# A change to a kernel

A Trainium2 kernel in Tile. Each change is traced through the code before it is run; then its result is given, and at the end why.

## The inputs

From the reference program:

~~~python
D_MODEL = 1024
BATCH = 1
SEQ = 1024
DEPTH = 1
N_HEADS = 8
QK_NOPE_DIM = 64
QK_ROPE_DIM = 32
V_HEAD_DIM = 64
Q_LORA_RANK = 384
KV_LORA_RANK = 256
ROPE_THETA = 10000.0
Q_BLOCK = 128
SSM_CHANNELS = D_MODEL // 2
SSM_GROUP = 16
SSM_GROUPS = SSM_CHANNELS // SSM_GROUP
SSM_STATE = 64
SSM_DIRS = 2
DT_MIN = 1e-3
DT_MAX = 1e-1
FFN_HIDDEN = ((8 * D_MODEL // 3 + 255) // 256) * 256
N_BRANCHES = 2
EPS = 1e-6
SPLITS = [Q_LORA_RANK, Q_LORA_RANK + KV_LORA_RANK, Q_LORA_RANK + KV_LORA_RANK + QK_ROPE_DIM, Q_LORA_RANK + KV_LORA_RANK + QK_ROPE_DIM + SSM_CHANNELS]
IN_COLS = Q_LORA_RANK + KV_LORA_RANK + QK_ROPE_DIM + SSM_CHANNELS + N_BRANCHES * D_MODEL
kernel_name = 'hybrid_mla_s5_sandwich_adaln_block'
_first_inputs = setup_inputs
_narrow_inputs = setup_inputs
~~~

The reference program's inputs, by name, type and shape:

~~~text
x: float32 [1, 1024, 1024]
c: float32 [1, 1024]
positions: int32 [1, 1024]
w_ada: float32 [1, 1024, 6144]
b_ada: float32 [1, 6144]
g_pre_mix: float32 [1, 1024]
g_post_mix: float32 [1, 1024]
g_pre_ffn: float32 [1, 1024]
g_post_ffn: float32 [1, 1024]
w_in: float32 [1, 1024, 3232]
g_q_norm: float32 [1, 384]
g_kv_norm: float32 [1, 256]
w_uq: float32 [1, 384, 768]
w_uk: float32 [1, 256, 512]
w_uv: float32 [1, 256, 512]
w_attn_out: float32 [1, 512, 1024]
ssm_lambda_re: float32 [1, 2, 32, 64]
ssm_lambda_im: float32 [1, 2, 32, 64]
ssm_log_dt: float32 [1, 2, 32]
ssm_b_re: float32 [1, 2, 32, 64, 16]
ssm_b_im: float32 [1, 2, 32, 64, 16]
ssm_c_re: float32 [1, 2, 32, 16, 64]
ssm_c_im: float32 [1, 2, 32, 16, 64]
ssm_d: float32 [1, 512]
w_glu: float32 [1, 512, 2048]
w_mix_out: float32 [1, 1024, 1024]
w_ffn_in: float32 [1, 1024, 5632]
w_ffn_out: float32 [1, 2816, 1024]
~~~

## The kernel

This version passes the check below. Parts that the changes do not touch are left out, as marked.

~~~python
import math
from contextlib import ExitStack
import numpy as np
import concourse.bass as bass
import concourse.tile as tile
from concourse import mybir
F32 = mybir.dt.float32
F32R = mybir.dt.float32r
I32 = mybir.dt.int32
AF = mybir.ActivationFunctionType
ALU = mybir.AluOpType
PSUM = bass.MemoryType.PSUM
DRAM = bass.MemoryType.DRAM
P = 128
S = 1024
D = 1024
KD = D // P
HF = 512
NH = 8
EPS = 1e-6
SCALE = (64 + 32) ** -0.5
MAGIC = 12582912.0
TWO_PI = 2.0 * math.pi
PI_F = 3.1415925
NJ = 8
NG = 32
GB = 4
NBLK = NG // GB
FGROUPS = [4, 4, 4, 4, 3, 3]
KEEP0, ADA0, ADAN = 2, 18, 2
def _split_const(v, bits):
    m, e = math.frexp(v)
    hi = math.ldexp(math.floor(m * (1 << bits)), e - bits)
    return hi, v - hi
# ... lines 35 to 37 left out
LN2_HI, LN2_LO = 0.693359375, -2.12194440e-4
class Ops:
    def __init__(self, nc, eng=None):
        self.nc = nc
        self.eng = eng or nc.vector
    def tt(self, o, a, b, op):
        return self.eng.tensor_tensor(o, a, b, op=op)
    def ts(self, o, a, s1, op0, s2=None, op1=None):
        if s2 is None:
            return self.nc.vector.tensor_scalar(o, a, s1, None, op0=op0)
        return self.nc.vector.tensor_scalar(o, a, s1, s2, op0=op0, op1=op1)
    def stt(self, o, a, s, b, op0, op1):
        return self.nc.vector.scalar_tensor_tensor(o, a, s, b, op0=op0, op1=op1)
    def cmul(self, ore, oim, are, aim, bre, bim, t1, t2, t3, t4, conj_b=False):
        tt = self.tt
        tt(t1, are, bre, ALU.mult)
        tt(t2, aim, bim, ALU.mult)
        tt(t3, are, bim, ALU.mult)
        tt(t4, aim, bre, ALU.mult)
        if conj_b:
            tt(ore, t1, t2, ALU.add)
            tt(oim, t4, t3, ALU.subtract)
        else:
            tt(ore, t1, t2, ALU.subtract)
            tt(oim, t4, t3, ALU.add)
def _body(tc, a, out, tap=lambda *x: None):
    nc = tc.nc
    V, A_, PE, G, SY = nc.vector, nc.scalar, nc.tensor, nc.gpsimd, nc.sync
    ops = Ops(nc)
    tt, ts, stt, cmul = ops.tt, ops.ts, ops.stt, ops.cmul
    pops = Ops(nc, nc.gpsimd)
    es = ExitStack()
    def pool(name, bufs=1, space=None, side=None, stack=None):
        kw = {}
        if space is not None:
            kw["space"] = space
        if side is not None:
            kw["side"] = side
        return (stack or es).enter_context(tc.tile_pool(name=name, bufs=bufs, **kw))
    dram = pool("dram", space=DRAM)
    const = pool("const")
    udram = dram.tile([NJ, 512, P], F32, name="udram")
    ydram = dram.tile([P, NG * P], F32, name="ydram")
    kdram = dram.tile([NG, 16, 240], F32, name="kdram")
    pdram = dram.tile([6, P, S], F32, name="pdram")
    gdram = dram.tile([16, P, S], F32, name="gdram")
    rdram = dram.tile([2, 16, S], F32, name="rdram")
    cst = const.tile([P, 147], F32, name="cst")
# ... lines 86 to 91 left out
    ones = const.tile([P, P], F32, name="ones")
    V.memset(ones, 1.0)
    hpi = const.tile([P, 1], F32, name="hpi")
    V.memset(hpi, math.pi / 2)
    vecs = const.tile([P, 85], F32, name="vecs")
# ... lines 97 to 99 left out
    g_pre2, g_post2 = vecs[:, 64:72], vecs[:, 72:80]
    g_q, g_kv = vecs[:, 80:83], vecs[:, 83:85]
    ada = const.tile([P, 48], F32, name="ada")
    sil = const.tile([P, D], F32, name="sil")
    pending = []
    def later(dst, src):
        pending.append((dst, src))
    def flush():
        while pending:
            A_.dma_start(*pending.pop(0))
    class WStream:
        def __init__(self, wp, tiles, cap, bufs, tag="w"):
            self.wp, self.tiles, self.cap, self.bufs, self.tag = wp, tiles, cap, bufs, tag
            self.raw, self.spl, self.keep = {}, {}, {}
            self.nd = self.ns = self.ng = 0
        def _new(self, kind, dt, b):
            return self.wp.tile([P, self.cap], dt, name=self.tag + kind, tag=self.tag + kind, bufs=b)
        def load(self, n=1):
            for _ in range(n):
                if self.nd < len(self.tiles):
                    src, w = self.tiles[self.nd]
                    t = self._new("raw", F32, self.bufs[0])[:, 0:w]
                    SY.dma_start(t, src)
                    self.raw[self.nd] = t
                    self.nd += 1
        def split(self, n=1):
            for _ in range(n):
                if self.ns < len(self.tiles):
                    if self.nd <= self.ns:
                        self.load()
                    i = self.ns
                    w = self.tiles[i][1]
                    t = self.raw.pop(i)
                    if i in self.keep:
                        hi, lo = (self.keep[i].tile([P, w], F32R, name=f"{self.tag}{n}{i}") for n in ("hi", "lo"))
                    else:
                        hi = self._new("hi", F32R, self.bufs[1])[:, 0:w]
                        lo = self._new("lo", F32R, self.bufs[1])[:, 0:w]
                    A_.copy(hi, t)
                    tt(lo, t, hi.bitcast(F32), ALU.subtract)
                    self.spl[i] = (hi, lo)
                    self.ns += 1
        def get(self, ahead=1, more=2):
            i = self.ng
            self.ng += 1
            if self.ns <= i + ahead:
                self.split(i + ahead + 1 - self.ns)
            self.load(max(0, self.ns + more - self.nd))
            return self.spl.pop(i)
    def mm3(ps, w, rhi, rlo, k, first, last):
        whi, wlo = w
        c = slice(k * P, (k + 1) * P)
        PE.matmul(ps, whi[:, c], rhi, start=first, stop=False)
        PE.matmul(ps, whi[:, c], rlo, start=False, stop=False)
        PE.matmul(ps, wlo[:, c], rhi, start=False, stop=last)
    def reduce_angle(q, x):
        for sc in (8192.0, 1.0):
            ts(q, x, 1.0 / (TWO_PI * sc), ALU.mult)
            ts(q, q, MAGIC, ALU.add)
            ts(q, q, MAGIC, ALU.subtract)
            for cc in (C1, C2, C3):
                stt(x, q, -cc * sc, x, ALU.mult, ALU.add)
        ts(x, x, PI_F, ALU.min, -PI_F, ALU.max)
    def sincos(x, q, s, c):
        A_.activation(s, x, AF.Sin)
        A_.activation(q, x, AF.Abs)
        A_.activation(c, q, AF.Sin, scale=-1.0, bias=hpi)
    def exp_acc(pl, o, x, n):
        k = pl.tile([P, n], F32, name="ex_k", tag="ex_k")
        r = pl.tile([P, n], F32, name="ex_r", tag="ex_r")
        q = pl.tile([P, n], F32, name="ex_q", tag="ex_q")
        ki = pl.tile([P, n], I32, name="ex_i", tag="ex_i")
# ... lines 172 to 183 left out
        tt(o, q, ki.bitcast(F32), ALU.mult)
    def norm_sums(ps, src, first=True, last=True):
        w = src.shape[1] // P
        for j in range(w):
            PE.matmul(ps[:, j:j + 1], src[:, j * P:(j + 1) * P], ones[:, 0:1], start=first and j == 0,
                      stop=last and j == w - 1)
    def norm_rstd(ps, n, w):
        q, y, t = (const.tile([P, NJ], F32, name=f"nq{i}", tag=f"nq{i}", bufs=2)[:, 0:w] for i in range(3))
        ts(q, ps[:, 0:w], 1.0 / n, ALU.mult, EPS, ALU.add)
        V.tensor_copy(t, q.bitcast(I32))
        ts(t, t, -0.5, ALU.mult, 1597463007.0, ALU.add)
        V.tensor_copy(y.bitcast(I32), t)
        for _ in range(3):
            tt(t, y, y, ALU.mult)
            tt(t, t, q, ALU.mult)
            ts(t, t, -0.5, ALU.mult, 1.5, ALU.add)
            tt(y, y, t, ALU.mult)
        return y
    def norm_spread(ps, y, d):
        w = y.shape[1]
        tt(d.rearrange("p (j c) -> p j c", c=P), ident.unsqueeze(1).to_broadcast([P, w, P]),
           y.unsqueeze(2).to_broadcast([P, w, P]), ALU.mult)
        PE.matmul(ps, ones, d, start=True, stop=True)
# ... lines 207 to 211 left out
    hhi = hp.tile([P, KD, S], F32R, name="hhi")
    hlo = hp.tile([P, KD, S], F32R, name="hlo")
# ... lines 214 to 216 left out
    def ps_mm():
        return psp.tile([P, HF], F32, name="mm", tag="mm")
    def ps_s5():
        return psp.tile([P, HF], F32, name="s5", tag="s5")
    starts = [sum(FGROUPS[:i]) for i in range(len(FGROUPS) + 1)]
    last = len(FGROUPS) - 1
    units = []
    for g, n in enumerate(FGROUPS):
        for hs in ((0,), (1,)) if g in (0, last) else ((0, 1),):
            units += [("in", p, hs) for p in range(starts[g], starts[g + 1])] + [("out", g, hs)]
    def uq_w(i):
        return a["wuq"][i], 3 * P
    def glu_w(m):
        return [(a["wglu"][2 * m + i], 4 * P) for i in range(2)]
    wl = [(a["win"][i], KD * P) for i in range(26)]
    wl += [uq_w(i) for i in range(4)] + [(a["wuk"][i], 2 * P) for i in range(4)] + [(a["wuv"], 2 * HF)]
    wl += glu_w(0) + [uq_w(4), uq_w(6)] + glu_w(1) + [uq_w(5), uq_w(7)]
    for m in range(2, KD):
        wl += glu_w(m)
    wl += [(a["wao"][m], KD * P) for m in range(4)]
    mix0 = len(wl)
    wl += [(a["wmix"][m], KD * P) for m in range(KD)] + [(a["wmix"][m], KD * P) for m in range(KEEP0)]
    for kind, i, hs in units:
        if kind == "in":
            wl += [(a["wfi"][2 * i], KD * P), (a["wfi"][2 * i + 1], KD * P)]
        else:
            wl += [(a["wfo"][m, :, starts[i] * P:starts[i + 1] * P], FGROUPS[i] * P) for m in range(KD)]
    win = WStream(wp, wl, D, (2, 3))
    tw_r = s5c.tile([P, NG, NJ], F32, name="tw_r")
    tw_i = s5c.tile([P, NG, NJ], F32, name="tw_i")
    tm_r = s5c.tile([P, NG, NJ], F32, name="tm_r")
    tm_i = s5c.tile([P, NG, NJ], F32, name="tm_i")
    ea_r = s5c.tile([P, NG, 8], F32, name="ea_r")
    ea_i = s5c.tile([P, NG, 8], F32, name="ea_i")
    eb_r = s5c.tile([P, NG, 16], F32, name="eb_r")
    eb_i = s5c.tile([P, NG, 16], F32, name="eb_i")
    r8 = s5c.tile([P, NG], F32, name="r8")
    fk_r = s5c.tile([P, NG], F32, name="fk_r")
    fk_i = s5c.tile([P, NG], F32, name="fk_i")
    dd = s5c.tile([P, NBLK, 16], F32, name="dd")
    def s5_tables(tp, sp):
        N = NG
        def new(nm, shape=None):
            return tp.tile(shape or [P, N], F32, name=nm)
# ... lines 261 to 288 left out
        tt(fi, u1, den, ALU.mult)
        def cm(o, x, y, conj_b=False):
            pops.cmul(o[0], o[1], x[0], x[1], y[0], y[1], u1, u2, u3, u4, conj_b)
        def pair(nm):
            return new(nm + "r"), new(nm + "i")
        a2, a4, e2, e4, e8, om, fm = (pair(n) for n in ("a2", "a4", "e2", "e4", "e8", "om", "fm"))
# ... lines 295 to 314 left out
        def bc(z, n):
            return z.unsqueeze(1).to_broadcast([P, n, N])
# ... lines 317 to 326 left out
        def bg(z, n):
            return z.unsqueeze(2).to_broadcast([P, N, n])
        big = [new(f"wb{i}", [P, N, 8]) for i in range(4)]
        G.tensor_scalar(e8[1], e8[1], sgn_dir, None, op0=ALU.mult)
# ... lines 331 to 343 left out
    def rope_tables(tp):
        t = tp.tile([P, D], F32, name="nr", tag="nr")
        pi, ang, q, s, c = (t[:, i * P:(i + 1) * P] for i in range(5))
        pi = pi.bitcast(I32)
        SY.dma_start(pi, a["pos"])
        V.tensor_copy(ang, pi)
        ts(ang, ang, invf, ALU.mult)
        reduce_angle(q, ang)
        yield
        sincos(ang, q, s, c)
        for i, x in enumerate((c, s)):
            A_.dma_start(rdram[i].rearrange("f (j c) -> j f c", c=P), x)
    def ada_tile(pl, i):
        t = pl.tile([P, D], F32, name="wada", tag="wada", bufs=5)
        SY.dma_start(t, a["wada"][i])
        return t
    def ada_reduce(pl, t, i):
        V.scalar_tensor_tensor(t, t, 1.0, sil, op0=ALU.mult, op1=ALU.mult, accum_out=ada[:, i:i + 1])
        tt(ada[:, i:i + 1], ada[:, i:i + 1], b_ada[:, i:i + 1], ALU.add)
    with ExitStack() as p0:
        xp = pool("xp", stack=p0)
        x2 = pool("x2", bufs=1, stack=p0)
        tp = pool("s5t", stack=p0)
        SY.dma_start(sil, a["c"].partition_broadcast(P))
        sp = tp.tile([P, 96], F32, name="sp")
        SY.dma_start(sp, a["s5a"])
        SY.dma_start(dd, a["s5d"])
        xT = xp.tile([P, KD, S], F32, name="xT")
        for k in range(KD):
            SY.dma_start(xT[:, k, :], a["xT"][k])
        rs = xp.tile([P, S], F32, name="rs")
        pr = ps_s5()
        for k in range(KD):
            sq = x2.tile([P, S], F32, name="sq", tag="wada", bufs=5)
# ... lines 378 to 386 left out
        gsc = xp.tile([P, KD], F32, name="gsc")
        def cond(k):
            t8, t0 = nxt.pop(0)
            ada_reduce(x2, t8, 8 + k)
            ada_reduce(x2, t0, k)
            stt(gsc[:, k:k + 1], ada[:, 8 + k:9 + k], 1.0, g_pre[:, k:k + 1], ALU.add, ALU.mult)
        uw = []
        for k in range(2):
            uw.append(win.get(0, 0))
            cond(k)
            if k == 0:
                win.load(1)
            nxt.append((ada_tile(x2, 10 + k), ada_tile(x2, 2 + k)))
            if k == 0:
                win.load(1)
        uw.append(win.get(0, 0))
        win.load(1)
        rc = norm_rstd(pr, D, NJ)
        for h in range(2):
            ps = ps_s5()
            norm_spread(ps, rc[:, 4 * h:4 * h + 4], x2.tile([P, HF], F32, name="dg", tag="dg", bufs=2))
            A_.copy(rs[:, h * HF:(h + 1) * HF], ps)
        win.keep[3] = x2
        uw.append(win.get(0, 0))
        ups = [[f() for _ in range(2)] for f in (ps_mm, ps_mm, ps_s5, ps_s5)]
        def h_prep(k):
            tt(xT[:, k, :], xT[:, k, :], rs, ALU.mult)
            A_.activation(xT[:, k, :], xT[:, k, :], AF.Identity, scale=gsc[:, k:k + 1], bias=ada[:, k:k + 1])
            A_.copy(hhi[:, k, :], xT[:, k, :])
        h_prep(0)
        for k in range(KD):
            if k + 1 < KD:
# ... lines 419 to 421 left out
                if k + 4 < KD:
                    nxt.append((ada_tile(x2, 12 + k), ada_tile(x2, 4 + k)))
            if k == 4 or k == 5:
                win.load(1)
            tt(hlo[:, k, :], xT[:, k, :], hhi[:, k, :].bitcast(F32), ALU.subtract)
# ... lines 427 to 436 left out
    def u_out(m, ps):
        for h in range(2):
            t = ev.tile([P, HF], F32, name="ev", tag="ev")
            A_.copy(t, ps[h])
            A_.dma_start(udram[4 * h:4 * h + 4, m * P:(m + 1) * P, :].rearrange("j q c -> q j c"),
                         t.rearrange("q (j c) -> q j c", c=P))
    st = {}
    def s5_load(b):
        if b < NBLK:
            t = s5b.tile([P, 256], F32, name="sbp", tag="sbp", bufs=3)
            SY.dma_start(t, a["s5b"][:, b, :])
            st[b] = dict(sb=t)
    def tmp(shape, tag):
        t = s5b.tile([P, 512], F32, name=tag, tag=tag)
        return t.rearrange("p (a b c) -> p a b c", b=shape[0], c=shape[1]) if shape else t
    def pw_b(t, b):
        return t[:, b * GB:(b + 1) * GB, :].unsqueeze(3).to_broadcast([P, GB, NJ, 16])
    def par_b(t, i):
        return t[:, i * 64:(i + 1) * 64].rearrange("p (g h) -> p g h", h=16)
    def b4(z):
        return z.unsqueeze(2).to_broadcast([P, GB, NJ, 16])
    def s5_A(b):
# ... lines 459 to 463 left out
        er = s5b.tile([P, GB, P], F32, name="er", tag="er", bufs=2)
        ei = s5b.tile([P, GB, P], F32, name="ei", tag="ei", bufs=2)
        tm = [tmp((8, 16), f"t{i}") for i in range(4)]
        gs = slice(b * GB, (b + 1) * GB)
        def ea(t):
            return t[:, gs, :].unsqueeze(3).to_broadcast([P, GB, 8, 16])
        def eb(t):
            return t[:, gs, :].unsqueeze(2).to_broadcast([P, GB, 8, 16])
# ... lines 472 to 474 left out
    def s5_T(b):
        q = st[b]
        w = []
        for i, v in enumerate(q["v"]):
# ... lines 479 to 481 left out
            t = s5b.tile([P, 514], F32, name=f"w{i}", tag=f"w{i}")[:, 0:512]
# ... lines 483 to 485 left out
        u = s5b.tile([P, 512], F32, name="u", tag="u", bufs=3)
        SY.dma_start(u, udram.rearrange("j (h g) c -> (j h) (g c)", g=NG)[:, b * 512:(b + 1) * 512])
        q["u"] = u
        r = s5b.tile([P, GB, P], F32, name="r", tag="r")
# ... lines 490 to 494 left out
    def s5_X(b):
        q = st[b]
        q["x"] = []
        for i in range(2):
            ps = ps_s5()
            for g in range(GB):
                c = slice(g * P, (g + 1) * P)
                PE.matmul(ps[:, c], q["w"][i][:, c], q["u"][:, c], start=True, stop=True)
            q["x"].append(ps)
    def s5_S(b):
        q = st[b]
        er, ei = (t.rearrange("p g c -> p (g c)") for t in q["e"])
        z = [s5b.tile([P, 512], F32, name=f"z{i}", tag=f"z{i}") for i in range(2)]
# ... lines 508 to 511 left out
        for i in range(2):
            t = s5b.tile([P, 514], F32, name=f"s{i}", tag=f"w{i}")
# ... lines 514 to 519 left out
        g = [s5b.tile([P, 512], F32, name=f"g{i}", tag=f"g{i}", bufs=2) for i in range(2)]
# ... lines 521 to 523 left out
    def s5_M(b):
        q = st[b]
        tm = [tmp((NJ, 16), f"t{i}") for i in range(4)]
        mr = s5b.tile([P, GB, NJ, 16], F32, name="mr", tag="mr")
        mi = s5b.tile([P, GB, NJ, 16], F32, name="mi", tag="mi")
# ... lines 529 to 539 left out
        bp = [s5b.tile([P, GB + 1, 16], F32, name=f"bp{i}", tag=f"bp{i}") for i in range(2)]
        for t in bp:
            V.memset(t[:, GB, :], 0.0)
        tm = [s5b.tile([P, GB, 16], F32, name=f"tb{i}", tag=f"tb{i}") for i in range(4)]
        def fb(t):
            return t[:, gs].unsqueeze(2).to_broadcast([P, GB, 16])
        cmul(bp[0][:, 0:GB, :], bp[1][:, 0:GB, :], fb(fk_r), fb(fk_i), par_b(q["sb"], 0), par_b(q["sb"], 1), *tm)
        q["bp"] = bp
    def s5_K(b):
        q = st[b]
        pf, pb = ps_s5(), ps_s5()
        for d, ps in enumerate((pf, pb)):
# ... lines 552 to 557 left out
        kk = s5b.tile([P, 240], F32, name="kk", tag="kk")
# ... lines 559 to 564 left out
        tz = s5b.tile([P, GB, P], F32, name="tz", tag="tz")
# ... lines 566 to 569 left out
    def s5_O(b):
        q = st.pop(b)
        ps = ps_s5()
        for g in range(GB):
            c = slice(g * P, (g + 1) * P)
            for i in range(2):
                PE.matmul(ps[:, c], q["m"][i][:, g].rearrange("p j h -> p (j h)"), q["g"][i][:, c],
                          start=(i == 0), stop=False)
            PE.matmul(ps[:, c], q["t"][:, g, :], q["u"][:, c], start=False, stop=True)
        y = ev.tile([P, HF], F32, name="ev", tag="ev")
        A_.copy(y, ps)
        A_.dma_start(ydram[:, b * 512:(b + 1) * 512], y)
# ... lines 582 to 612 left out
    def s5_next():
        next(s5, None)
# ... lines 615 to 635 left out
    for i in range(4, 10):
        def done(ps, i=i):
            for h in range(2):
                t = ev.tile([P, HF], F32, name="ev", tag="ev")
                A_.copy(t, ps[h])
                A_.dma_start(pdram[i - 4, :, h * HF:(h + 1) * HF], t)
# ... lines 642 to 644 left out
    halves = [slice(0, HF), slice(HF, S)]
    def nr_tile():
        return nr.tile([P, S], F32, name="nr", tag="nr")
    def lat_norm(rows, gcol, hi, lo, al, mk_ps, more=()):
        nk = len(rows)
        raw = []
# ... lines 651 to 667 left out
        rc = norm_rstd(sums, nk * P, NJ)
        rs = []
# ... lines 670 to 682 left out
    qhi, qlo = ([qnp.tile([P, S], F32R, name=f"q{n}{k}") for k in range(3)] for n in ("hi", "lo"))
    tags = {f"n{i}": f"t{i}" for i in range(4)}
    def q_scratch(n):
        if n in tags:
            return tmp(None, tags[n])
        return s5b.tile([P, GB, P], F32, name=n, tag=n, bufs=2).rearrange("p g c -> p (g c)")
# ... lines 689 to 691 left out
    def ada_load(n, pl, tag, bufs=None):
        for _ in range(min(n, len(ada_rest))):
            i = ada_rest.pop(0)
            t = pl.tile([P, D], F32, name=tag, tag=tag, bufs=bufs)
            G.dma_start(t, a["wada"][i])
            ada_live.append((t, i))
    def ada_do():
        while ada_live:
            ada_reduce(None, *ada_live.pop(0))
    tap("@gates", None)
    for i in range(10, 26):
        def done(ps, i=i):
            for h in range(2):
                t = ev.tile([P, HF], F32, name="ev", tag="ev")
                A_.activation(t, ps[h], AF.Sigmoid)
                A_.dma_start(gdram[i - 10, :, h * HF:(h + 1) * HF], t)
# ... lines 708 to 714 left out
    for _ in s5:
        pass
    for _ in q_norm:
# ... lines 718 to 725 left out
    vhi = vp.tile([P, NJ, 4, 130], F32R, name="vhi")
    vlo = vp.tile([P, NJ, 4, 130], F32R, name="vlo")
# ... lines 728 to 732 left out
    csb = [rp.tile([P, S], F32, name=f"cs{i}") for i in range(2)]
    G.memset(vhi[:, :, :, 64:66].bitcast(F32), 1.0)
    G.memset(vlo[:, :, :, 64:66].bitcast(F32), 0.0)
    qkd = {n: dram.tile([2, 512 if n != "qr" else 256, S], F32, name=n + "d") for n in ("qn", "kn", "qr")}
    krd = dram.tile([2, 32, S], F32, name="krd")
    mbd = dram.tile([KD, P, S], F32, name="mbd")
    def dense_tile(kk, hi_in, lo_in):
        w = win.get()
        pss = []
        for h, c in enumerate(halves):
            ps = (ps_mm, ps_s5)[h]()
            for k in range(kk):
                mm3(ps, w, hi_in[k][:, c], lo_in[k][:, c], k, k == 0, k == kk - 1)
            pss.append(ps)
        return pss
    def split_store(src, scale, c, dst):
        flush()
        hi = sg.tile([P, HF], F32R, name="sghi", tag="sghi")
        lo = sg.tile([P, HF], F32R, name="sglo", tag="sglo")
        A_.activation(hi, src, AF.Copy, scale=scale)
        stt(lo, src, scale, hi.bitcast(F32), ALU.mult, ALU.subtract)
        for i, x in enumerate((hi, lo)):
            later(dst[i][:, c], x.bitcast(F32))
    kvhi, kvlo = ([kvp.tile([P, S], F32R, name=f"kv{n}{k}") for k in range(2)] for n in ("hi", "lo"))
    scr_t = {}
    def scratch(n):
        tag, c = (("gb", 0), ("gb", 1), ("sgm", 0), ("sgm", 1))[int(n[1])]
        if tag not in scr_t:
            scr_t[tag] = gp.tile([P, S], F32, name=tag, tag=tag)
        return scr_t[tag][:, halves[c]]
    kv_norm = lat_norm((3, 4), g_kv, kvhi, kvlo, scratch, ps_mm)
    yhi = [yp.tile([P, S], F32R, name=f"yhi{k}") for k in range(4)]
    ylo = [yp.tile([P, S], F32R, name=f"ylo{k}") for k in range(4)]
# ... lines 766 to 779 left out
    def k_rope():
# ... lines 781 to 783 left out
        kr = rp.tile([P, S], F32, name="kr", tag="qra", bufs=2)
# ... lines 785 to 787 left out
        kt = rp.tile([P, S], F32, name="kt", tag="qrb")[0:32]
# ... lines 789 to 792 left out
        krh = rp.tile([P, S], F32R, name="krh", tag="qra", bufs=2)[0:32]
# ... lines 794 to 797 left out
    def uq_nope(i):
        pss = dense_tile(3, qhi, qlo)
        for c, ps in zip(halves, pss):
            split_store(ps, SCALE, c, [qkd["qn"][e, i * P:(i + 1) * P, :] for e in range(2)])
    def uq_rope(i):
        t = rp.tile([P, S], F32, name="qra", tag="qra", bufs=2)
        u = rp.tile([P, S], F32, name="qrb", tag="qrb")
        for c, ps in zip(halves, dense_tile(3, qhi, qlo)):
            tt(t[:, c], ps, csb[0][:, c], ALU.mult)
        for c, ps in zip(halves, dense_tile(3, qhi, qlo)):
            tt(u[:, c], ps, csb[1][:, c], ALU.mult)
            tt(t[:, c], t[:, c], u[:, c], ALU.add)
            split_store(t[:, c], SCALE, c, [qkd["qr"][e, i * P:(i + 1) * P, :] for e in range(2)])
    def uk_tile(m):
        pss = dense_tile(2, kvhi, kvlo)
        for c, ps in zip(halves, pss):
            split_store(ps, 1.0, c, [qkd["kn"][e, m * P:(m + 1) * P, :] for e in range(2)])
    def uv_tiles():
        whi, wlo = win.get()
# ... lines 817 to 830 left out
    def gb_load(m):
        if m < KD:
            gbs[m] = gp.tile([P, S], F32, name="gb", tag="gb")
            later(gbs[m], gdram[m])
    def glu(m):
# ... lines 836 to 841 left out
        sgm = gp.tile([P, S], F32, name="sgm", tag="sgm")
# ... lines 843 to 857 left out
    for _ in kv_norm:
# ... lines 859 to 866 left out
    for _ in ych:
        pass
    tap("@glu", None)
    for _ in krope:
# ... lines 871 to 878 left out
    NQK = 3
    qk_es = ExitStack()
    qkp = pool("qk", stack=qk_es)
    qt = {n: [qkp.tile([P, S], F32R, name=f"{n}{b}") for b in range(NQK)] for n in ("qhi", "qlo", "khi", "klo")}
# ... lines 883 to 886 left out
    def load_qk(h):
        b = h % NQK
        for i in range(2):
            for n, src in ((("khi", "klo")[i], "kn"), (("qhi", "qlo")[i], "qn")):
                SY.dma_start(qt[n][b][0:64].bitcast(F32), qkd[src][i, 64 * h:64 * h + 64, :])
            SY.dma_start(qt[("qhi", "qlo")[i]][b][64:96].bitcast(F32), qkd["qr"][i, 32 * h:32 * h + 32, :])
    mxd = dram.tile([NH, S], F32, name="mxd")
    mcol = {}
    def max_tile(h, t, pieces):
        b = h % NQK
        if t == 0:
            mcol[h] = const.tile([P, NJ, 2], F32, name="mcol", tag="mcol", bufs=2)
        for j in range(2):
            PE.matmul(pieces[j], qt["qhi"][b][0:96, t * P:(t + 1) * P], qt["khi"][b][0:96, halves[j]],
                      start=True, stop=True)
    def max_row(h, ps):
        PE.transpose(ps[0:NJ, 0:P], mcol.pop(h)[:, :, 0], ident)
        row = const.tile([NJ, P], F32R, name="mrow", tag="mrow", bufs=2)
        A_.activation(row, ps[0:NJ, 0:P], AF.Copy, scale=-1.0)
        SY.dma_start(mxd[h].rearrange("(t c) -> t c", c=P), row.bitcast(F32))
        SY.dma_start(qt["qhi"][h % NQK][96:97].bitcast(F32), mxd[h:h + 1, :])
    def max0_step(t):
        pc = ps_mm(), ps_s5()
        max_tile(0, t, pc)
        for j in range(2):
            V.reduce_max(mcol[0][:, t, j:j + 1], pc[j], axis=mybir.AxisListType.X)
# ... lines 913 to 932 left out
    ohi = [op.tile([P, S], F32R, name=f"ohi{k}") for k in range(4)]
    olo = [op.tile([P, S], F32R, name=f"olo{k}") for k in range(4)]
    ap = pool("att", bufs=2, stack=at_es)
    psat = pool("psatt", bufs=1, space=PSUM, stack=pa_es)
    sd = dram.tile([2, NH, S], F32, name="sd")
    oraw = {}
    def mx_ps():
        return psat.tile([P, S], F32, name="mx", tag="mx")
    def scores(h, kt):
        ps = psat.tile([P, S], F32, name="sc", tag="sc", bufs=2)
# ... lines 943 to 948 left out
        p = ap.tile([P, S], F32, name="p", tag="p")
        hi = ap.tile([P, S], F32R, name="phi", tag="phi", bufs=3)
# ... lines 951 to 953 left out
    def p_low(p, hi):
        lo = ap.tile([P, S], F32R, name="plo", tag="plo", bufs=3)
        tt(lo, p, hi.bitcast(F32), ALU.subtract)
        return hi, lo
    pv_ps = {}
    def pv(h, kt, p):
        e, q = h % 2, h // 2
        hi, lo = p
        if kt == 0:
            pv_ps[h] = psat.tile([P, S], F32, name="pv", tag="pv")
        ps = pv_ps[h]
# ... lines 965 to 969 left out
        if kt == NJ - 1:
            pv_ps.pop(h)
            t = ap.tile([P, S], F32, name="oraw", tag="oraw", bufs=3)
# ... lines 973 to 979 left out
    def norm_a(q):
        rc = ap.tile([P, 16], F32, name="rc", tag="rc")
        SY.dma_start(rc, sd[0, 2 * q:2 * q + 2, :].rearrange("a (p n) -> (a p) n", n=16))
        rcp[q] = rc
    def norm_b(q):
        rc = rcp.pop(q)
        V.reciprocal(rc, rc)
        SY.dma_start(sd[1, 2 * q:2 * q + 2, :].rearrange("a (p n) -> (a p) n", n=16), rc)
        rb = ap.tile([P, S], F32, name="rb", tag="rb", bufs=1)
        for e in range(2):
            SY.dma_start(rb[64 * e:64 * e + 64], sd[1, 2 * q + e, :].partition_broadcast(64))
        rcp[q] = rb
    def norm_c(q):
        rb = rcp.pop(q)
        for e in range(2):
            r = slice(64 * e, 64 * e + 64)
            tt(rb[r], rb[r], oraw.pop(2 * q + e)[r], ALU.mult)
        A_.copy(ohi[q], rb)
        tt(olo[q], rb, ohi[q].bitcast(F32), ALU.subtract)
# ... lines 999 to 1001 left out
    LAG = 2
    LEAD = NJ + 3
# ... lines 1004 to 1036 left out
    def ps_b():
        return psb.tile([P, HF], F32, name="mm", tag="mm")
    def big(dt):
        return mha.tile([P, KD, HF], dt, name="mh", tag="mh")
    tap("@ao", None)
    mxt = [(big(F32R), big(F32R)) for _ in range(2)]
    with ExitStack() as m_es:
        mp = pool("mp", bufs=2, stack=m_es)
        gm = {}
        def gm_load(m):
            if m < KD:
                gm[m] = [mp.tile([P, S], F32, name=n, tag=n) for n in ("ga", "mb")]
                later(gm[m][0], gdram[KD + m])
                later(gm[m][1], mbd[m])
        def ao_mm(ps, w, m, h, ks):
            o = m % 2 * 4
            for k in ks:
                c = slice((o + k) * P, (o + k + 1) * P)
                for wi, x in ((0, ohi), (0, olo), (1, ohi)):
                    PE.matmul(ps, w[wi][:, c], x[k][:, halves[h]], start=(k == 0 and x is ohi and wi == 0),
                              stop=(k == 3 and wi == 1))
        def ao_out(ps, m, h):
            c = halves[h]
            ga, mb = gm[m]
            t = mp.tile([P, HF], F32, name="t", tag="t")
            hi, lo = mxt[h]
            tt(t, ps, ga[:, c], ALU.mult)
            tt(t, t, mb[:, c], ALU.add)
            A_.copy(hi[:, m, :], t)
            tt(lo[:, m, :], t, hi[:, m, :].bitcast(F32), ALU.subtract)
# ... lines 1067 to 1091 left out
    def row_big():
        return mhb.tile([P, KD, HF], F32, name="mr", tag="mr")
    c2_es = ExitStack()
    c2 = pool("c2", bufs=2, stack=c2_es)
    x1d = dram.tile([KD, P, S], F32, name="x1d")
    gg1 = const.tile([P, KD], F32, name="gg1")
    gs2 = const.tile([P, KD], F32, name="gs2")
    gg2 = const.tile([P, KD], F32, name="gg2")
    sh2 = ada[:, 24:32]
    tt(gg1, ada[:, 16:24], g_post, ALU.mult)
    stt(gs2, ada[:, 32:40], 1.0, g_pre2, ALU.add, ALU.mult)
    h2t = {}
    def half_tile(pl, nm, bufs=None):
        return pl.tile([P, HF], F32, name=nm, tag=nm, bufs=bufs or 2)
    def add_square(pl, acc, first, src):
        if first:
            A_.activation(acc, src, AF.Square)
            return
        q = half_tile(pl, "sq")
        A_.activation(q, src, AF.Square)
        tt(acc, acc, q, ALU.add)
    def col_rstd(pl, acc, o):
        ps = ps_b()
        norm_sums(ps, acc)
        rc = norm_rstd(ps, D, 4)
        yield
        ps = ps_b()
        norm_spread(ps, rc, half_tile(pl, "ht"))
        A_.copy(o, ps)
        yield
    def mix_tile(m, h, mo, acc, first):
        w = kept.pop(m) if h and m in kept else win.get()
        if not h and m >= KEEP0:
            kept[m] = w
        ps = ps_b()
        hi, lo = mxt[h]
        for k in range(KD):
            mm3(ps, w, hi[:, k, :], lo[:, k, :], k, k == 0, k == KD - 1)
        A_.copy(mo[:, m, :], ps)
        add_square(c2, acc, first, ps)
    def chain(h, mo, acc):
        c = halves[h]
        hi, lo = h2t[h] = big(F32R), big(F32R)
        rs = half_tile(c2, "rs", 1)
        xs = {}
        def load(m):
            if m < KD:
                xs[m] = half_tile(c2, "xk", 2)
                A_.dma_start(xs[m], a["xT"][m][:, c])
        for m in range(2):
            load(m)
        yield from col_rstd(c2, acc, rs)
        acc2 = half_tile(c2, "acc2", 1)
        for m in range(KD):
            r = mo[:, m, :]
            tt(r, r, rs, ALU.mult)
            stt(r, r, gg1[:, m:m + 1], xs.pop(m), ALU.mult, ALU.add)
            add_square(c2, acc2, m == 0, r)
            load(m + 2)
            A_.dma_start(x1d[m][:, c], r)
            if m % 2:
                yield
        rs2 = half_tile(c2, "rs", 1)
        yield from col_rstd(c2, acc2, rs2)
        for m in range(KD):
            t = half_tile(c2, "ht")
            tt(t, mo[:, m, :], rs2, ALU.mult)
            A_.activation(t, t, AF.Identity, scale=gs2[:, m:m + 1], bias=sh2[:, m:m + 1])
            A_.copy(hi[:, m, :], t)
            tt(lo[:, m, :], t, hi[:, m, :].bitcast(F32), ALU.subtract)
            if m % 2:
                yield
    tap("@mix", None)
    mos = [row_big() for _ in range(2)]
    accs = [half_tile(c2, f"acc{h}", 1) for h in range(2)]
    kept = {}
    with ExitStack() as k_es:
        kp = pool("kp", side="right", stack=k_es)
        for m in range(KEEP0, KD):
            win.keep[mix0 + m] = kp
        for m in range(KD):
            mix_tile(m, 0, mos[0], accs[0], m == 0)
        ch0 = chain(0, mos[0], accs[0])
        for i, m in enumerate((*range(KEEP0, KD), *range(KEEP0))):
            mix_tile(m, 1, mos[1], accs[1], i == 0)
            next(ch0, None)
            if i > 3:
                next(ch0, None)
        for _ in ch0:
            pass
    ch1 = chain(1, mos[1], accs[1])
    ff_es = ExitStack()
    fp = pool("fp", stack=ff_es)
    ft = {}
    def ffn_in(p, hs):
        wg, wu = win.get(), win.get()
        if p not in ft:
            ft[p] = tuple(fp.tile([P, S], F32R, name=n, tag=n, bufs=5) for n in ("fhi", "flo"))
        for h in hs:
            c = halves[h]
            pg, pu = ps_b(), ps_b()
            hi, lo = h2t[h]
            for w, ps in ((wg, pg), (wu, pu)):
                for k in range(KD):
                    mm3(ps, w, hi[:, k, :], lo[:, k, :], k, k == 0, k == KD - 1)
            t = fp.tile([P, HF], F32, name="silu", tag="silu", bufs=2)
            A_.activation(t, pg, AF.Silu)
            tt(t, pu, t, ALU.mult)
            fh, fl = ft[p]
            A_.copy(fh[:, c], t)
            tt(fl[:, c], t, fh[:, c].bitcast(F32), ALU.subtract)
    def ffn_out(g, m, hs):
        w = win.get()
        n = FGROUPS[g]
        for h in hs:
            c = halves[h]
            ps = ps_b()
            for k in range(n):
                fh, fl = ft[starts[g] + k]
                mm3(ps, w, fh[:, c], fl[:, c], k, k == 0, k == n - 1)
            r = facc[h][:, m, :]
            if g == 0:
                A_.copy(r, ps)
            else:
                tt(r, ps, r, ALU.add)
    def final(h, acc):
        c = halves[h]
        xs = {}
        def load(m):
            if m < KD:
                xs[m] = half_tile(c2, "xk", 2)
                (SY if h else A_).dma_start(xs[m], x1d[m][:, c])
        for m in range(2):
            load(m)
        rs = half_tile(c2, "rs", 1)
        yield from col_rstd(c2, acc, rs)
        for m in range(KD):
            r = facc[h][:, m, :]
            tt(r, r, rs, ALU.mult)
            stt(r, r, gg2[:, m:m + 1], xs.pop(m), ALU.mult, ALU.add)
            load(m + 2)
            (SY if h else A_).dma_start(out[m][:, c], r)
            if m % 2:
                yield
    tap("@ffn", None)
    facc = {}
    facs = [half_tile(c2, f"acc{h}", 1) for h in range(2)]
    fin = iter(())
    for u, (kind, i, hs) in enumerate(units):
        if u >= 10:
            ada_do()
            ada_load(1, fp, "wada", 2)
        if kind == "in":
            ffn_in(i, hs)
            if i < starts[1]:
                for _ in range(4):
                    next(ch1, None)
        else:
            if i == 0:
                for h in hs:
                    facc[h] = row_big()
            for m in range(KD):
                ffn_out(i, m, hs)
                if i == last:
                    add_square(c2, facs[hs[0]], m == 0, facc[hs[0]][:, m, :])
        if i >= starts[last] and hs == (1,):
            next(fin, None)
        if kind == "out" and i == last:
            for _ in fin:
                pass
            if hs == (0,):
                tt(gg2, ada[:, 40:48], g_post2, ALU.mult)
            fin = final(hs[0], facs[hs[0]])
    for _ in fin:
        pass
# ... lines 1267 to 1273 left out
def _prep(inp):
    def get(n):
        return np.asarray(inp[n])
    def wt(w, k, m):
        return w.reshape(k, P, m, P).transpose(2, 1, 0, 3).reshape(m, P, k * P)
    r = {}
    x = get("x")[0]
    r["xT"] = x.reshape(P, NJ, D).transpose(2, 1, 0).reshape(KD, P, S)
    r["c"] = get("c")[0]
    pos = get("positions")[0].reshape(P, NJ).T
# ... lines 1284 to 1302 left out
    fh = 22 * P
# ... lines 1304 to 1306 left out
    def col(v):
        return v.reshape(-1, P).T
    r["vecs"] = np.concatenate([col(get(n)[0]) for n in (
        "b_ada", "g_pre_mix", "g_post_mix", "g_pre_ffn", "g_post_ffn", "g_q_norm", "g_kv_norm")], axis=1)
    def dp(v):
        return v.transpose(0, 2, 1).reshape(P, NG)
# ... lines 1313 to 1329 left out
def kernel(**inputs):
# ... lines 1331 to 1334 left out
    args = {
        n: nc.dram_tensor("in_" + n, v.shape, mybir.dt.from_np(v.dtype), kind="ExternalInput").ap()
        for n, v in arrays.items()
    }
    out = nc.dram_tensor("out_xt", (KD, P, S), F32, kind="ExternalOutput").ap()
# ... lines 1340 to 1346 left out
~~~

## The check

Each version is built for the chip and then run in the instruction-level simulator with its race detector on. The run must end, and the outputs must be finite and agree with the reference within bounds. A version can fail by a data race, a semaphore race, a deadlock, NaN or inf, wrong values, a read of memory that it has not written, or a refusal by the build. The simulator fills memory that was never written with NaN and refuses most reads of bytes that still belong to an earlier tile. Tile gives a tile its slot at its first write; tiles of one tag take their slots in the order in which the code first writes them, while other ready work may be reordered; a deadlock over slots is found when the kernel is built.

## Change 1, to the kernel above

~~~diff
--- before.py
+++ after.py
@@ -28,6 +28,7 @@
 NBLK = NG // GB
 FGROUPS = [4, 4, 4, 4, 3, 3]
 KEEP0, ADA0, ADAN = 2, 18, 2
+PACE0, PACE1 = (2, 1), (3, 2)
 def _split_const(v, bits):
     m, e = math.frexp(v)
     hi = math.ldexp(math.floor(m * (1 << bits)), e - bits)
@@ -131,7 +132,7 @@
                     w = self.tiles[i][1]
                     t = self.raw.pop(i)
                     if i in self.keep:
-                        hi, lo = (self.keep[i].tile([P, w], F32R, name=f"{self.tag}{n}{i}") for n in ("hi", "lo"))
+                        hi, lo = self.keep[i]()
                     else:
                         hi = self._new("hi", F32R, self.bufs[1])[:, 0:w]
                         lo = self._new("lo", F32R, self.bufs[1])[:, 0:w]
@@ -239,7 +240,7 @@
     for kind, i, hs in units:
         if kind == "in":
             wl += [(a["wfi"][2 * i], KD * P), (a["wfi"][2 * i + 1], KD * P)]
-        else:
+        elif i < last or hs == (0,):
             wl += [(a["wfo"][m, :, starts[i] * P:starts[i + 1] * P], FGROUPS[i] * P) for m in range(KD)]
     win = WStream(wp, wl, D, (2, 3))
     tw_r = s5c.tile([P, NG, NJ], F32, name="tw_r")
@@ -406,7 +407,7 @@
             ps = ps_s5()
             norm_spread(ps, rc[:, 4 * h:4 * h + 4], x2.tile([P, HF], F32, name="dg", tag="dg", bufs=2))
             A_.copy(rs[:, h * HF:(h + 1) * HF], ps)
-        win.keep[3] = x2
+        win.keep[3] = lambda: [x2.tile([P, D], F32R, name=n) for n in ("w3hi", "w3lo")]
         uw.append(win.get(0, 0))
         ups = [[f() for _ in range(2)] for f in (ps_mm, ps_mm, ps_s5, ps_s5)]
         def h_prep(k):
@@ -1101,35 +1102,63 @@
     tt(gg1, ada[:, 16:24], g_post, ALU.mult)
     stt(gs2, ada[:, 32:40], 1.0, g_pre2, ALU.add, ALU.mult)
     h2t = {}
-    def half_tile(pl, nm, bufs=None):
-        return pl.tile([P, HF], F32, name=nm, tag=nm, bufs=bufs or 2)
-    def add_square(pl, acc, first, src):
-        if first:
-            A_.activation(acc, src, AF.Square)
-            return
-        q = half_tile(pl, "sq")
-        A_.activation(q, src, AF.Square)
-        tt(acc, acc, q, ALU.add)
-    def col_rstd(pl, acc, o):
+    backlog = []
+    def tick():
+        flush()
+        while backlog:
+            try:
+                next(backlog[0])
+                return
+            except StopIteration:
+                backlog.pop(0)
+    def drain():
+        while backlog:
+            tick()
+        flush()
+    def prod(ps, w, hi, lo, n):
+        for k in range(n):
+            mm3(ps, w, hi(k), lo(k), k, k == 0, k == n - 1)
+            if k % 2:
+                tick()
+    def half_tile(pl, nm, bufs=None, n=HF):
+        return pl.tile([P, n], F32, name=nm, tag=nm, bufs=bufs or 2)
+    class Squares:
+        def __init__(self, pl, acc):
+            self.pl, self.acc, self.q, self.first = pl, acc, None, True
+        def add(self, src):
+            if self.first:
+                A_.activation(self.acc, src, AF.Square)
+                self.first = False
+                return
+            q = half_tile(self.pl, "sq", n=src.shape[1])
+            A_.activation(q, src, AF.Square)
+            self.end()
+            self.q = q
+        def end(self):
+            if self.q is not None:
+                tt(self.acc, self.acc, self.q, ALU.add)
+                self.q = None
+    def col_rstd(sq, scr):
+        sq.end()
+        yield
         ps = ps_b()
-        norm_sums(ps, acc)
-        rc = norm_rstd(ps, D, 4)
-        yield
-        ps = ps_b()
-        norm_spread(ps, rc, half_tile(pl, "ht"))
-        A_.copy(o, ps)
-        yield
-    def mix_tile(m, h, mo, acc, first):
+        norm_sums(ps, sq.acc)
+        rc = norm_rstd(ps, D, sq.acc.shape[1] // P)
+        yield
+        yield
+        ps = ps_b()[:, 0:sq.acc.shape[1]]
+        norm_spread(ps, rc, scr[:, 0:sq.acc.shape[1]])
+        return ps
+    def mix_tile(m, h, mo, sq):
         w = kept.pop(m) if h and m in kept else win.get()
         if not h and m >= KEEP0:
             kept[m] = w
         ps = ps_b()
         hi, lo = mxt[h]
-        for k in range(KD):
-            mm3(ps, w, hi[:, k, :], lo[:, k, :], k, k == 0, k == KD - 1)
+        prod(ps, w, lambda k: hi[:, k, :], lambda k: lo[:, k, :], KD)
         A_.copy(mo[:, m, :], ps)
-        add_square(c2, acc, first, ps)
-    def chain(h, mo, acc):
+        sq.add(ps)
+    def chain(h, mo, sq, n1, n2):
         c = halves[h]
         hi, lo = h2t[h] = big(F32R), big(F32R)
         rs = half_tile(c2, "rs", 1)
@@ -1137,52 +1166,58 @@
         def load(m):
             if m < KD:
                 xs[m] = half_tile(c2, "xk", 2)
-                A_.dma_start(xs[m], a["xT"][m][:, c])
+                later(xs[m], a["xT"][m][:, c])
         for m in range(2):
             load(m)
-        yield from col_rstd(c2, acc, rs)
-        acc2 = half_tile(c2, "acc2", 1)
+        ps = yield from col_rstd(sq, rs)
+        A_.copy(rs, ps)
+        yield
+        sq2 = Squares(c2, half_tile(c2, "acc2", 1))
         for m in range(KD):
             r = mo[:, m, :]
             tt(r, r, rs, ALU.mult)
             stt(r, r, gg1[:, m:m + 1], xs.pop(m), ALU.mult, ALU.add)
-            add_square(c2, acc2, m == 0, r)
+            sq2.add(r)
+            later(x1d[m][:, c], r)
+            for _ in range(n1):
+                yield
             load(m + 2)
-            A_.dma_start(x1d[m][:, c], r)
-            if m % 2:
-                yield
         rs2 = half_tile(c2, "rs", 1)
-        yield from col_rstd(c2, acc2, rs2)
+        ps = yield from col_rstd(sq2, rs2)
+        A_.copy(rs2, ps)
+        yield
+        def low(m, t):
+            stt(lo[:, m, :], t, sh2[:, m:m + 1], hi[:, m, :].bitcast(F32), ALU.add, ALU.subtract)
+        prev = None
         for m in range(KD):
             t = half_tile(c2, "ht")
-            tt(t, mo[:, m, :], rs2, ALU.mult)
-            A_.activation(t, t, AF.Identity, scale=gs2[:, m:m + 1], bias=sh2[:, m:m + 1])
-            A_.copy(hi[:, m, :], t)
-            tt(lo[:, m, :], t, hi[:, m, :].bitcast(F32), ALU.subtract)
-            if m % 2:
+            stt(t, mo[:, m, :], gs2[:, m:m + 1], rs2, ALU.mult, ALU.mult)
+            A_.activation(hi[:, m, :], t, AF.Identity, bias=sh2[:, m:m + 1])
+            if prev:
+                low(*prev)
+            prev = m, t
+            for _ in range(n2):
                 yield
+        low(*prev)
     tap("@mix", None)
     mos = [row_big() for _ in range(2)]
-    accs = [half_tile(c2, f"acc{h}", 1) for h in range(2)]
+    sqs = [Squares(c2, half_tile(c2, f"acc{h}", 1)) for h in range(2)]
     kept = {}
     with ExitStack() as k_es:
         kp = pool("kp", side="right", stack=k_es)
         for m in range(KEEP0, KD):
-            win.keep[mix0 + m] = kp
+            win.keep[mix0 + m] = lambda m=m: [kp.tile([P, D], F32R, name=f"kp{n}{m}") for n in ("hi", "lo")]
         for m in range(KD):
-            mix_tile(m, 0, mos[0], accs[0], m == 0)
-        ch0 = chain(0, mos[0], accs[0])
-        for i, m in enumerate((*range(KEEP0, KD), *range(KEEP0))):
-            mix_tile(m, 1, mos[1], accs[1], i == 0)
-            next(ch0, None)
-            if i > 3:
-                next(ch0, None)
-        for _ in ch0:
-            pass
-    ch1 = chain(1, mos[1], accs[1])
+            mix_tile(m, 0, mos[0], sqs[0])
+        backlog.append(chain(0, mos[0], sqs[0], *PACE0))
+        for m in (*range(KEEP0, KD), *range(KEEP0)):
+            mix_tile(m, 1, mos[1], sqs[1])
+        drain()
+    backlog.append(chain(1, mos[1], sqs[1], *PACE1))
     ff_es = ExitStack()
     fp = pool("fp", stack=ff_es)
     ft = {}
+    facc = {}
     def ffn_in(p, hs):
         wg, wu = win.get(), win.get()
         if p not in ft:
@@ -1192,78 +1227,90 @@
             pg, pu = ps_b(), ps_b()
             hi, lo = h2t[h]
             for w, ps in ((wg, pg), (wu, pu)):
-                for k in range(KD):
-                    mm3(ps, w, hi[:, k, :], lo[:, k, :], k, k == 0, k == KD - 1)
+                prod(ps, w, lambda k: hi[:, k, :], lambda k: lo[:, k, :], KD)
             t = fp.tile([P, HF], F32, name="silu", tag="silu", bufs=2)
             A_.activation(t, pg, AF.Silu)
             tt(t, pu, t, ALU.mult)
             fh, fl = ft[p]
             A_.copy(fh[:, c], t)
             tt(fl[:, c], t, fh[:, c].bitcast(F32), ALU.subtract)
-    def ffn_out(g, m, hs):
-        w = win.get()
-        n = FGROUPS[g]
-        for h in hs:
-            c = halves[h]
-            ps = ps_b()
-            for k in range(n):
-                fh, fl = ft[starts[g] + k]
-                mm3(ps, w, fh[:, c], fl[:, c], k, k == 0, k == n - 1)
-            r = facc[h][:, m, :]
-            if g == 0:
-                A_.copy(r, ps)
-            else:
-                tt(r, ps, r, ALU.add)
-    def final(h, acc):
-        c = halves[h]
+    def ffn_out(g, m, h, w, c0=0, n=HF):
+        ps = ps_b()[:, 0:n]
+        tiles = ft_group[g]
+        c = slice(h * HF + c0, h * HF + c0 + n)
+        prod(ps, w, lambda k: tiles[k][0][:, c], lambda k: tiles[k][1][:, c], FGROUPS[g])
+        r = facc[h][:, m, c0:c0 + n]
+        if g == 0:
+            A_.copy(r, ps)
+        else:
+            tt(r, ps, r, ALU.add)
+        return r
+    def final(h, c0, n, sq, rs):
+        c = slice(h * HF + c0, h * HF + c0 + n)
         xs = {}
         def load(m):
             if m < KD:
-                xs[m] = half_tile(c2, "xk", 2)
-                (SY if h else A_).dma_start(xs[m], x1d[m][:, c])
+                xs[m] = half_tile(c2, "xk", 2)[:, 0:n]
+                later(xs[m], x1d[m][:, c])
         for m in range(2):
             load(m)
-        rs = half_tile(c2, "rs", 1)
-        yield from col_rstd(c2, acc, rs)
+        ps = yield from col_rstd(sq, rs)
+        if rs is not None and h == 0:
+            A_.copy(rs, ps)
+            ps = rs
+        yield
         for m in range(KD):
-            r = facc[h][:, m, :]
-            tt(r, r, rs, ALU.mult)
-            stt(r, r, gg2[:, m:m + 1], xs.pop(m), ALU.mult, ALU.add)
+            r = facc[h][:, m, c0:c0 + n]
+            tt(r, r, ps, ALU.mult)
+            G.tensor_tensor(r, r, xs.pop(m), op=ALU.add) if h else tt(r, r, xs.pop(m), ALU.add)
+            later(out[m][:, c], r)
+            yield
             load(m + 2)
-            (SY if h else A_).dma_start(out[m][:, c], r)
-            if m % 2:
+            if not h:
                 yield
     tap("@ffn", None)
-    facc = {}
-    facs = [half_tile(c2, f"acc{h}", 1) for h in range(2)]
-    fin = iter(())
+    ft_group = {}
+    out_w = {}
+    QF = HF // 2
     for u, (kind, i, hs) in enumerate(units):
+        if hs == (1,) and i == 0:
+            drain()
         if u >= 10:
             ada_do()
             ada_load(1, fp, "wada", 2)
         if kind == "in":
+            if i == starts[last + 1] - 1 and hs == (0,):
+                win.keep[win.ng + 2] = lambda: [fp.tile([P, D], F32R, name="wada", tag="wada", bufs=2)
+                                                [:, 0:FGROUPS[last] * P] for _ in range(2)]
             ffn_in(i, hs)
-            if i < starts[1]:
-                for _ in range(4):
-                    next(ch1, None)
-        else:
-            if i == 0:
+            continue
+        ft_group[i] = [ft[p] for p in range(starts[i], starts[i + 1])]
+        if i == 0:
+            facc[hs[0]] = row_big()
+        if i < last:
+            for m in range(KD):
+                w = win.get()
                 for h in hs:
-                    facc[h] = row_big()
+                    ffn_out(i, m, h, w)
+            continue
+        if hs == (0,):
+            tt(gg2, ada[:, 40:48], g_post2, ALU.mult)
+            whi, wlo = big(F32R), big(F32R)
+            for m in range(1, KD):
+                win.keep[win.ng + m] = lambda m=m: [x[:, m, 0:FGROUPS[last] * P] for x in (whi, wlo)]
+        drain()
+        for c0, n in ((0, HF),) if hs == (0,) else ((0, QF), (QF, QF)):
+            h = hs[0]
+            sq = Squares(c2, half_tile(c2, "acc0" if h == 0 else "acc1", 1)[:, 0:n])
             for m in range(KD):
-                ffn_out(i, m, hs)
-                if i == last:
-                    add_square(c2, facs[hs[0]], m == 0, facc[hs[0]][:, m, :])
-        if i >= starts[last] and hs == (1,):
-            next(fin, None)
-        if kind == "out" and i == last:
-            for _ in fin:
-                pass
-            if hs == (0,):
-                tt(gg2, ada[:, 40:48], g_post2, ALU.mult)
-            fin = final(hs[0], facs[hs[0]])
-    for _ in fin:
-        pass
+                if h == 0:
+                    out_w[m] = win.get()
+                r = ffn_out(i, m, h, out_w[m], c0, n)
+                sq.add(r)
+                A_.activation(r, r, AF.Copy, scale=gg2[:, m:m + 1])
+            drain()
+            backlog.append(final(h, c0, n, sq, half_tile(c2, "rs", 1)))
+    drain()
     ff_es.close()
     c2_es.close()
     pb_es.close()
~~~

### Trace

1. Diff by hunk.
 - `PACE0, PACE1` are constants.
 - `split`: the kept pair now comes from `self.keep[i]()`.
 - `wl`: the last group's `wfo` is listed once, for `hs == (0,)`.
 - `win.keep[3]` and the `kp` entries become lambdas.
 - New helpers are `tick`, `drain`, `prod` and the `Squares` class (tag `sq`).
 - `col_rstd` uses `rs` as the diagonal's scratch and returns PSUM.
 - `chain` queues its DMAs with `later`, and uses tags `xk`, `rs`, `acc2`, `ht`.
 - `ffn_out` and `final` take column ranges.
 - The unit loop keeps the last weights in `wada` and `mh` slots, applies `gg2` early, and splits the last half into two 256-column quarters.

2. Weight count. `units` has 10 entries for group 0, 15 for groups 1 to 3, 4 for group 4 and 8 for group 5, so u runs 0 to 36. Group 5 is in 19, 20, 21 for half 0 (u 29 to 31), out (32), in for half 1 (33 to 35), out (36). `elif i < last or hs == (0,)` lists eight `wfo` tiles at u 32 and none at 36. At u 36 `if h == 0: out_w[m] = win.get()` is skipped. Gets and list agree, and the lookahead past the end is stopped by `self.ns < len(self.tiles)`.

3. Are the keep indices set before their split? Before u 31 the last get was ng-1 with `ahead=1`, so ns = ng+1. `win.keep[win.ng + 2]` is set before `ffn_in`, whose second get splits ng+2, the first `wfo`. At u 32 ng is that tile and ns = ng+1; keys ng+1 to ng+7 are then new. The lambdas bind `m=m`. Widths: raw is 3*128 = 384, `x[:, m, 0:384]` fits in 512, and the `wada` slice is also 384. The indices agree.

4. `wada` slots (two). Could an ada load still want one at u 31? `gg1`, `gs2` and `sh2` read `ada[:, 16:40]` before or during the mix, and `p0` covers 0 to 15. Provided those columns are loaded by then, at most the eight columns 40 to 47 remain, one load per unit from u 10: loads at 10 to 17, reduces by u 18. The `ada_rest` line is left out, but the reads bound it. Both slots are free at u 31, and `gg2` at u 32 reads finished columns.

5. `mh` slots. `whi, wlo` are first written by the split of m = 1 at u 32. The tiles before them are `h2t[0]`, last read in `ffn_in(21, (0,))` at u 31, and `h2t[1]`, needed to u 35. The release of `h2t[0]` depends on matmuls already traced, so two slots come free. `out_w` then lives to u 36 with no further `big` call.

6. Deferred DMAs: is an `xk` tile read before its load is issued? Chain: `load(0)`, `load(1)`, then `sq.end()` and a yield; the next `tick` begins with `flush()`. In the loop, `load(m + 2)` follows the yields of trip m; trip m+1 uses the older tile, yields, and the flush issues m+2 before trip m+2 reads it. `final` with h = 1 has one yield per trip: tile 2 is queued in the step that runs trip 1, flushed at the next tick, read in trip 2. The last `out[7]` is followed by a yield, and `drain` ends in `flush()`. Every read has its writer ahead of it. The `x1d` store is flushed before `mo` changes again, since the second loop only reads `mo`.

7. `h2t[1]` is complete before use: `if hs == (1,) and i == 0: drain()` precedes `ffn_in(0, (1,))` at u 5. `facc[1]` is written at u 9, after `mos[1]` has had its last read.

8. `ht` (two slots). Trip m writes t(m), then `low(*prev)` reads t(m-1); t(m+1) needs t(m-1) gone, and that read is already traced. Values: (mo·gs2)·rs2, then `Identity` with bias into hi, and lo = (t + sh2) − hi. This keeps the residual.

9. `sq` (two slots) with two owners in the mix of half 1. Suppose `sqs[1].q` holds one and `sq2.q` the other. A further `add` writes its new q before calling `self.end()`. Does that wedge? The write waits for a slot; the `end` that frees one is `tt(self.acc, self.acc, self.q)`, which reads only the old q and acc. It does not depend on the new write, and ready work on another engine, here VectorE, may be scheduled past a tile waiting for its slot. No cycle forms.

10. `acc1` (one slot) for the two quarters is the sharper case. In quarter 1, m = 0 ticks once (k = 1 of 3), which runs only `sq.end()` of quarter 0's `final`. Then `sq.add(r)` writes the new acc, while the old acc is still to be read by `norm_sums`, traced at the tick inside m = 1. That read needs `end` (VectorE, already traced), a PSUM slot and PE. The matmuls before it on PE need `out_w` and PSUM slots freed by `tt(r, ps, r)` on VectorE, not the blocked Square. ScalarE holds only the Square, the in-place Copy and `xk` loads, none feeding `norm_sums`. The release can therefore happen, and the order is acyclic.

11. `rs` (one slot). Final 0 is drained at u 36 before the quarters start, and quarter 0's final is drained before quarter 1's is queued. In `chain`, `norm_spread` writes the diagonal in `rs`, PE reads it, then `A_.copy(rs, ps)` overwrites it, an ordinary tracked hazard.

12. PSUM. A tick in the middle of `prod` opens another `ps_b` tile, hence another bank. The Trainium skill's PSUM page says a `first_mm` clears bits only in its own bank and quadrants, so the open product survives. `norm_sums` with w = 2 starts only at j = 0; column 1 finds its bit clear. The quarter final holds one bank over eight trips; `psb`'s buffer count is left out.

13. Operand rules. `tt(r, r, ps)` has one PSUM input, legal on VectorE by the same skill page. `G.tensor_tensor(r, r, xs...)` touches SBUF only, as GpSimd requires. `AF.Copy` with `scale=gg2[:, m:m + 1]` is a per-partition scale, which the skill's ScalarE page lists as an ordinary pointer operand; whether the builder treats Copy specially is not shown.

14. Values. The Square of r precedes the in-place gain on ScalarE with a tracked hazard, so the RMS uses ungained r; the result is r·gg2·rstd + x1, as before. `norm_rstd(ps, D, w)` still divides by 1024.

15. Weighing: nothing followed to a failure. The riskiest access is the second quarter's first write to `acc1`, closed by `norm_sums(ps, sq.acc)` depending only on the already traced `end`. Residual doubt lies with the Copy scale and the unseen pool sizes. The forecast is that the version passes.

Verdict before the run: it passes the check (chance of passing: 80 in 100).

### Result

The version passed the check.

## Why change 1 passed

A near version deadlocked:

~~~text
DeadlockException: Deadlock detected!
Tile whi_12219 (needed by I-12221, InstTensorCopy from kernel.py::139) is waiting for a slot of tag 'whi' (without tag= or offset=, a tile's tag is its name) of pool 'w' (bufs=3); all of that tag's slots are held by whi_11994, whi_12191, whi_12213.
Tile wraw_12223 (needed by I-12224, InstDMACopy from kernel.py::123) is waiting for a slot of tag 'wraw' (without tag= or offset=, a tile's tag is its name) of pool 'w' (bufs=2); all of that tag's slots are held by wraw_12195, wraw_12217.
If the tiles on a line above must be live at the same time, raise bufs= for their tag or give some of them another tag.
[cut]
~~~

From that version to this one:

~~~diff
--- before.py
+++ after.py
@@ -1280,4 +1280,7 @@
             ada_load(1, fp, "wada", 2)
         if kind == "in":
+            if i == starts[last + 1] - 1 and hs == (0,):
+                win.keep[win.ng + 2] = lambda: [fp.tile([P, D], F32R, name="wada", tag="wada", bufs=2)
+                                                [:, 0:FGROUPS[last] * P] for _ in range(2)]
             ffn_in(i, hs)
             continue
@@ -1294,5 +1297,5 @@
             tt(gg2, ada[:, 40:48], g_post2, ALU.mult)
             whi, wlo = big(F32R), big(F32R)
-            for m in range(KD):
+            for m in range(1, KD):
                 win.keep[win.ng + m] = lambda m=m: [x[:, m, 0:FGROUPS[last] * P] for x in (whi, wlo)]
         drain()
~~~

The riskiest place is the first `wfo` tile of the last group. `out_w` keeps it from the half-0 output until the half-1 quarters. With `ahead=1`, the second `win.get()` of the preceding `ffn_in` already splits it, so a keep entry made in the output unit comes too late. The added `win.keep[win.ng + 2]` precedes that `ffn_in` and moves the pair into the two `wada` slots.

The near version set keys in `range(KD)` only in the output unit; its m = 0 key was never consulted, and the pair stayed in the ring of `bufs=3`. `ffn_in` takes `wg` and `wu` before any matmul, and its second get splits one more: three slots beside the pinned one.

The message fits: `whi_11994` is likely m = 0, `whi_12191` and `whi_12213` the `wg` and `wu` of the `ffn_in` that follows the output unit, `whi_12219` the lookahead. From 12213 to 12219 are six ids, one split and load, with no matmul between.

The full cycle is cut, and the printed part does not settle it. Possibly the `lo` subtraction behind the blocked copy holds back VectorE's `sq.end()`, hence `norm_sums` among the `wg` matmuls. The rule, slots per tag and split-ahead, comes from the code and message. The near version built no program.

The trace in hindsight. The forecast was right. Step 3 decided it: the new key is set before `ffn_in`, "whose second get splits ng+2, the first `wfo`"; recounted, the first get splits ng+1 and the second ng+2. Step 4 then supplies the two free `wada` slots, resting partly on the left-out `ada_rest` line. The trace did not count the ring: `wg`, `wu` and the lookahead fill `bufs=3`, so a pinned fourth pair cannot fit.



The result settles, for build and simulator, the doubts of steps 12 and 13 about `psb`'s size and the Copy scale, and the slot arguments of steps 9 and 10, the first of which leaned on reordering. Step 5 rested on an unprinted `mh` buffer count. Chip behaviour: not run.

To carry over. When weights from a prefetching ring are kept beyond their unit, check that the keep entry exists before the lookahead splits that index, and count the ring slots left for the gets that follow.
